# A change to a kernel

A Trainium2 kernel in Tile. Each change is traced through the code before it is run; then its result is given, and at the end why.

## The inputs

From the reference program:

~~~python
D_MODEL = 2048
BATCH = 1
SEQ = 256
DEPTH = 1
CTX_LEN = 256
GRID_W = 64
RW_HEAD = 64
RW_WIDTH = D_MODEL // 2
RW_HEADS = RW_WIDTH // RW_HEAD
DECAY_LORA = 64
AAA_LORA = 64
CONV_W = 3
GN_EPS = 64e-5
MLA_HEADS = 8
QK_NOPE = 128
QK_ROPE = 64
QK_DIM = QK_NOPE + QK_ROPE
V_HEAD = 128
MLA_WIDTH = MLA_HEADS * V_HEAD
Q_LORA = 512
KV_LORA = 256
ROPE_BASE = 10000.0
Q_BLOCK = 128
EPS = 1e-6
IN_WIDTHS = (3 * RW_WIDTH,
             RW_WIDTH,
             2 * DECAY_LORA,
             2 * AAA_LORA,
             Q_LORA,
             KV_LORA,
             QK_ROPE,
             MLA_WIDTH,
             2 * D_MODEL)
IN_WIDTH = sum(IN_WIDTHS)
kernel_name = "hybrid_rwkv7_mla_prefix_dit_block"
f32 = jnp.float32
_drawn_inputs = setup_inputs
def setup_inputs(seed: int = 0) -> dict:
    key = jax.random.key(seed)
    ks = iter(jax.random.split(key, 32))
    nrm = lambda shape, s: jax.random.normal(next(ks), shape, f32) * s
    D = D_MODEL
    conv_centre = jnp.array([0.0, 1.0, 0.0], f32)[None, :, None]
    return {
        "x": nrm((BATCH, SEQ, D), 1.0),
        "c": nrm((BATCH, D), 1.0),
        "ctx": nrm((BATCH, CTX_LEN, D), 1.0),
        "c_ctx": nrm((D,), 1.0),
        "norm_w": 1.0 + nrm((DEPTH, D), 0.05),
        "w_mod": nrm((DEPTH, D, 3 * D), 0.5 * D ** -0.5),
        "b_mod": nrm((DEPTH, 3 * D), 0.01),
        "w_in": nrm((DEPTH, D, IN_WIDTH), D ** -0.5),
        "conv_rkv": conv_centre + nrm((DEPTH, CONV_W, 3 * RW_WIDTH), 0.2),
        "w0": jax.random.uniform(next(ks), (DEPTH, 2, RW_WIDTH), f32, -4.0, 1.0),
        "w_decay_up": nrm((DEPTH, 2, DECAY_LORA, RW_WIDTH), 0.1 * DECAY_LORA ** -0.5),
        "a0": nrm((DEPTH, 2, RW_WIDTH), 0.5),
        "w_a_up": nrm((DEPTH, 2, AAA_LORA, RW_WIDTH), 0.5 * AAA_LORA ** -0.5),
        "k_k": 0.85 + nrm((DEPTH, RW_WIDTH), 0.05),
        "k_a": 1.0 + nrm((DEPTH, RW_WIDTH), 0.05),
        "r_k": nrm((DEPTH, RW_HEADS, RW_HEAD), 0.1),
        "ln_x_w": 1.0 + nrm((DEPTH, RW_WIDTH), 0.05),
        "ln_x_b": nrm((DEPTH, RW_WIDTH), 0.01),
        "q_norm_w": 1.0 + nrm((DEPTH, Q_LORA), 0.05),
        "w_uq": nrm((DEPTH, Q_LORA, MLA_HEADS * QK_DIM), Q_LORA ** -0.5),
        "kv_norm_w": 1.0 + nrm((DEPTH, KV_LORA), 0.05),
        "w_ukv": nrm((DEPTH, KV_LORA, MLA_HEADS * (QK_NOPE + V_HEAD)), KV_LORA ** -0.5),
        "q_gain": 1.0 + nrm((DEPTH, QK_DIM), 0.05),
        "k_gain": 1.0 + nrm((DEPTH, QK_DIM), 0.05),
        "w_branch_rwkv": nrm((DEPTH, RW_WIDTH, D), RW_WIDTH ** -0.5),
        "w_branch_mla": nrm((DEPTH, MLA_WIDTH, D), MLA_WIDTH ** -0.5),
        "w_out": nrm((DEPTH, D, D), D ** -0.5),
    }
def setup_inputs(seed=0):
    import zlib
    import numpy as np
    out = dict(_drawn_inputs(seed))
    spreads = {}
    factors = {'c_ctx': 2.721,
     'norm_w': 3.056,
     'b_mod': 6.903,
     'w_decay_up': 64.0,
     'k_k': 200.0,
     'k_a': 5.99,
     'ln_x_w': 189.801,
     'ln_x_b': 200.0,
     'q_norm_w': 33.243,
     'w_uq': 6.361,
     'kv_norm_w': 34.882,
     'q_gain': 34.015,
     'k_gain': 34.458}
    for name, (base, spread) in spreads.items():
        noise = np.random.default_rng([zlib.crc32(name.encode()), seed]).standard_normal(out[name].shape)
        drawn = base * np.exp(spread * noise) if base else spread * noise
        out[name] = __import__('jax').numpy.asarray(drawn.astype(out[name].dtype))
    for name, factor in factors.items():
        out[name] = (out[name] * factor).astype(out[name].dtype)
    return out
~~~

## The kernel

This version passes the check below. Parts that the changes do not touch are left out, as marked.

~~~python
import math
from contextlib import ExitStack
import concourse.bass as bass
import concourse.tile as tile
from concourse import mybir
from concourse._compat import with_exitstack
F32 = mybir.dt.float32
F32R = mybir.dt.float32r
I32 = mybir.dt.int32
AF = mybir.ActivationFunctionType
ALU = mybir.AluOpType
AX = mybir.AxisListType
P = 128
D = 2048
KT = D // P
T = 256
TT = 2 * T
NPAIR = 8
CH = 64
NCK = TT // CH
NU = NCK
C0 = math.exp(-0.5)
MAGIC = float(0x5F3759DF)
QK_SCALE = 192.0 ** -0.5
_CW = [("ident", 128), ("ones", 128), ("tri", 130), ("mq", 128), ("mr", 128),
       ("z16", 128), ("z32", 128), ("bones", 128), ("hsel", 2),
       ("hmean", 2), ("sel2", 2), ("cos", 64), ("sin", 64)]
CO = {}
# ... lines 29 to 32 left out
NCONST = _o
_VW = [("norm", 16), ("bsh", 16), ("bsc", 16), ("bg", 16), ("cr", 24), ("ck", 24), ("cv", 24),
       ("a0", 16), ("kk", 8), ("ka", 8), ("rk", 8), ("lnw", 8), ("lnb", 8),
       ("qn", 4), ("kvn", 2), ("qg", 1), ("kg", 1), ("c", 32)]
VO = {}
# ... lines 38 to 41 left out
NVEC = _o
NSP = 3
LAG = 2
ORD2 = ''
NS1 = 0
NWM = 11
PRE = 1
LW = 1
NW = 3
MGN = [5, 3, 3, 3, 3, 3, 3, 8]
BGU = 1.2
BGM = 1.0
BG0 = 20
M1 = 20
FPB = 1
HP = 500
HS = 1
PB = 1
PF = 1
TLS = False
ORD1 = 'PAD'
ENG = {'P': mybir.EngineType.PE, 'A': mybir.EngineType.Activation, 'D': mybir.EngineType.DVE, 'S': mybir.EngineType.SP}
@with_exitstack
# ... lines 65 to 84 left out
):
    nc = tc.nc
    V, S, E = nc.vector, nc.scalar, nc.tensor
    PSUM = bass.MemoryType.PSUM
    cst = ctx.enter_context(tc.tile_pool(name="cst", bufs=1))
    wp = ctx.enter_context(tc.tile_pool(name="wp", bufs=2))
    dram = ctx.enter_context(tc.tile_pool(name="dram", bufs=2, space=bass.MemoryType.DRAM))
    cc = cst.tile([P, NCONST], F32, name="cc")
    vv = cst.tile([P, NVEC], F32, name="vv")
    nc.sync.dma_start(vv, vecs)
    nc.sync.dma_start(cc, consts)
    def con(name):
        o, w = CO[name]
        return cc[:, o:o + w]
    def vec(name, i, n=1):
        o, w = VO[name]
        return vv[:, o + i:o + i + n]
    ident = con("ident")
    dv = cst.tile([P, 48], F32, name="dv")
# ... lines 104 to 107 left out
    hmh = cst.tile([P, KT, TT], F32R, name="hmh")
    hml = cst.tile([P, KT, TT], F32R, name="hml")
    wdT = cst.tile([65, 2, TT], F32, name="wdT")
    adT = cst.tile([P, TT], F32, name="adT")
    V.memset(wdT[64:65], 1.0)
    ssil = cst.tile([P, KT, 32], F32, name="ssil")
    def rsqrt(pool, out_ap, x, n, tag="rs"):
        y = pool.tile([P, n], F32, name="rs_y", tag=tag + "_y")
        z = pool.tile([P, n], F32, name="rs_z", tag=tag + "_z")
        V.tensor_scalar(z.bitcast(I32), x.bitcast(I32), 1, None, ALU.arith_shift_right)
        V.tensor_scalar(y.bitcast(I32), z.bitcast(I32), -1.0, MAGIC, ALU.mult, ALU.add)
        for i in range(3):
            V.scalar_tensor_tensor(z, y, -0.5, y, ALU.mult, ALU.mult)
            V.tensor_tensor(z, z, x, ALU.mult)
            V.scalar_tensor_tensor(out_ap if i == 2 else y, z, 1.5, y, ALU.add, ALU.mult)
    def split(src, n, hi, lo):
        S.copy(hi, src)
        V.tensor_tensor(lo, src, hi.bitcast(F32), ALU.subtract)
    def weights(src, n, pool=wp, bufs=NSP):
        w = wp.tile([P, n], F32, name="w", tag="w", bufs=NW)
        nc.sync.dma_start(w, src)
        for i in range(2):
            h = pool.tile([P, n // 2], F32R, name="wh", tag="wh", bufs=bufs)
            l = pool.tile([P, n // 2], F32R, name="wl", tag="wl", bufs=bufs)
            with tc.high_priority(HP):
                split(w[:, n // 2 * i:n // 2 * i + n // 2], n // 2, h, l)
            yield h, l
    def mm3(ps, ah, al, bh, bl, start, stop):
        E.matmul(ps, lhsT=ah, rhs=bh, start=start, stop=False)
        E.matmul(ps, lhsT=ah, rhs=bl, start=False, stop=False)
        E.matmul(ps, lhsT=al, rhs=bh, start=False, stop=stop)
    def conv(dst, ps, taps, j, n):
        S.activation(dst, ps, AF.Copy, scale=vec(taps, 8 + j))
        d3 = dst.rearrange("p (n t) -> p n t", t=T)
        p3 = ps.rearrange("p (n t) -> p n t", t=T)
        V.scalar_tensor_tensor(d3[:, :, 1:T], p3[:, :, 0:T - 1], vec(taps, j), d3[:, :, 1:T], ALU.mult, ALU.add)
        V.scalar_tensor_tensor(d3[:, :, 0:T - 1], p3[:, :, 1:T], vec(taps, 16 + j), d3[:, :, 0:T - 1], ALU.mult, ALU.add)
    ckv = {}
    cvs = ExitStack()
    cvp = cvs.enter_context(tc.tile_pool(name="cvp", bufs=2))
    with tc.tile_pool(name="p1", bufs=2) as p1, tc.tile_pool(name="pp1", bufs=1, space=PSUM) as pp1:
        cv2 = vec("c", 0, 32)
        st = p1.tile([P, 32], F32, name="st", bufs=1)
        S.activation(st, cv2, AF.Tanh, scale=0.5)
# ... lines 152 to 155 left out
        def mod_a(k):
            pm = pp1.tile([P, 512], F32, name="pm", tag="m", bufs=2)
            for r in range(4):
                wm = p1.tile([P, 4, 256], F32, name="wm", tag="wm", bufs=NWM)
                nc.sync.dma_start(wm, w_mod_ss[k][:, 4 * r:4 * r + 4])
                for g in range(4):
                    E.matmul(pm[32 * g:32 * g + 32, 0:256], lhsT=ssil[:, 4 * r + g], rhs=wm[:, g],
                             start=r == 0, stop=r == 3, tile_position=(0, 32 * g))
            part = p1.tile([P, 256], F32, name="part", tag="part")
            S.copy(part, pm[:, 0:256])
            pms[k], parts[k] = pm, part
        def mod_b(k):
            pm, part = pms.pop(k), parts.pop(k)
            for i in range(2):
                E.matmul(pm[:, 256 + 2 * i:258 + 2 * i], lhsT=part[:, 128 * i:128 * i + 128], rhs=con("sel2"),
                         start=True, stop=True)
            mod = p1.tile([P, 4], F32, name="mod", tag="mod", bufs=4)
            V.tensor_scalar(mod[:, 0:2], pm[:, 256:258], vec("bsh", k), None, ALU.add)
            V.tensor_scalar(mod[:, 2:4], pm[:, 258:260], vec("bsc", k), 1.0, ALU.add, ALU.add)
            V.tensor_scalar(mod[:, 2:4], mod[:, 2:4], vec("norm", k), None, ALU.mult)
            mods[k] = mod
# ... lines 177 to 179 left out
        xT = p1.tile([P, KT, TT], F32, name="xT", bufs=1)
        for q in range(4):
            nc.sync.dma_start(xT[:, 4 * q:4 * q + 4], xcT[:, 4 * q:4 * q + 4])
        pst = pp1.tile([P, TT], F32, name="pst", tag="a3")
        for k in range(KT):
            sq = p1.tile([P, TT], F32, name="sq", tag="sq", bufs=4)
# ... lines 186 to 192 left out
        sqs = p1.tile([P, TT], F32, name="sqs", tag="sq", bufs=4)
        S.copy(sqs, pst)
        pst = pp1.tile([P, TT], F32, name="pst", tag="a4")
        for i in range(4):
            E.matmul(pst[:, 2 * i:2 * i + 2], lhsT=sqs[:, 128 * i:128 * i + 128], rhs=con("ones")[:, 0:2], start=True, stop=True)
        ms = p1.tile([P, 8], F32, name="ms", bufs=1)
        V.tensor_scalar(ms, pst[:, 0:8], 1.0 / (32 * D), 1e-6, ALU.mult, ALU.add)
        rms = p1.tile([P, 8], F32, name="rms", bufs=1)
        rsqrt(p1, rms, ms, 8)
        pst = pp1.tile([P, TT], F32, name="pst", tag="a5")
        for i in range(4):
            dg = p1.tile([P, P], F32, name="dg")
            V.tensor_scalar(dg, ident, rms[:, 2 * i:2 * i + 1], None, ALU.mult)
            E.matmul(pst[:, 128 * i:128 * i + 128], lhsT=con("ones"), rhs=dg, start=True, stop=True)
        rsb = p1.tile([P, TT], F32, name="rsb", bufs=1)
        S.copy(rsb, pst)
        acc = [pp1.tile([P, TT], F32, name=f"a{i}", tag=f"a{i}") for i in range(6)]
        wks = {}
        def first(k, half):
            wh, wl = wks[k][half]
            for i in range(3 * half, 3 * half + 3):
                cs = slice(128 * (i % 3), 128 * (i % 3) + 128)
                mm3(acc[i], wh[:, cs], wl[:, cs], hmh[:, k], hml[:, k], k == 0, k == KT - 1)
        with (tc.manual_schedule(engines={ENG[c] for c in ORD1}) if ORD1 else ExitStack()):
            for k in range(KT + LAG):
# ... lines 218 to 223 left out
                if k < KT:
# ... lines 225 to 227 left out
                    hx = p1.tile([P, TT], F32, name="hx", tag="hx")
# ... lines 229 to 238 left out
        for p in range(2):
            ck = cvp.tile([P, TT], F32, name="ck", tag="ck")
            conv(ck, acc[2 + 2 * p], "ck", p, 2)
            cv = cvp.tile([P, TT], F32, name="cv", tag="cv")
            conv(cv, acc[3 + 2 * p], "cv", p, 2)
            ckv[p] = (ck, cv)
    pp = ctx.enter_context(tc.tile_pool(name="pp", bufs=2, space=PSUM))
    def proj_g(tile_i, n):
        ps = pp.tile([P, 512], F32, name="acc", tag="acc", bufs=2)
        for q in range(2):
            for i, (wh, wl) in enumerate(weights(w_proj[tile_i, q], 1024)):
                for k in range(4):
                    cs = slice(128 * k, 128 * k + 128)
                    kk = 8 * q + 4 * i + k
                    mm3(ps[:, 0:n], wh[:, cs], wl[:, cs], hmh[:, kk, 0:n], hml[:, kk, 0:n], kk == 0, kk == KT - 1)
                    if n > T or k % 2:
                        yield
        return ps[:, 0:n]
    def whole(g):
        while True:
            try:
                next(g)
            except StopIteration as e:
                return e.value
    def proj(tile_i, n):
        return whole(proj_g(tile_i, n))
    gT = cst.tile([P, KT], F32, name="gT")
    def gate_g(j):
        pm = pp.tile([P, 512], F32, name="acc", tag="acc", bufs=2)
        for q in range(2):
            wg = wp.tile([P, 8, P], F32, name="w", tag="w", bufs=NW)
            nc.sync.dma_start(wg, w_mod_g[j, q])
            for k in range(8):
                g = k % 4
                E.matmul(pm[32 * g:32 * g + 32, 0:P], lhsT=ssil[:, 8 * q + k], rhs=wg[:, k],
                         start=q == 0 and k < 4, stop=q == 1 and k >= 4, tile_position=(0, 32 * g))
            yield
        part = wp.tile([P, P], F32, name="gpart", bufs=1)
        S.copy(part, pm[:, 0:P])
        E.matmul(pm[:, 256:258], lhsT=part, rhs=con("sel2"), start=True, stop=True)
        V.tensor_scalar(gT[:, j:j + 1], pm[:, 256:257], vec("bg", j), None, ALU.add)
    dr1 = ctx.enter_context(tc.tile_pool(name="dr1", bufs=1, space=bass.MemoryType.DRAM))
    thd = dr1.tile([2 * KT, P, T], F32, name="thd")
    def merge_gate_g(i):
        ps = yield from proj_g(40 + i, T)
        th = wp.tile([P, T], F32, name="th", tag="th", bufs=2)
        S.activation(th, ps, AF.Tanh, scale=0.5)
        nc.sync.dma_start(thd[i], th)
    zmd = dr1.tile([8, P, T], F32, name="zmd")
    kvd = dr1.tile([P, 2, TT], F32, name="kvd")
    qdd = dr1.tile([P, 4, T], F32, name="qdd")
    krd = dr1.tile([64, TT], F32, name="krd")
    def zm_g(i):
        ps = yield from proj_g(16 + i, T)
        th = wp.tile([P, T], F32, name="th", tag="th", bufs=2)
        S.activation(th, ps, AF.Tanh, scale=0.5)
        V.scalar_tensor_tensor(th, th, 1.0, ps, ALU.add, ALU.mult)
        nc.sync.dma_start(zmd[i], th)
        done.add(("zm", i))
    done = set()
    def spill(dst, ps):
        th = wp.tile([P, T], F32, name="th", tag="th", bufs=2)
        t = th[0:dst.shape[0]]
        S.copy(t, ps)
        nc.sync.dma_start(dst, t)
    def kv_g(i):
        ps = yield from proj_g(76 + i, TT)
        for j in range(2):
            spill(kvd[:, i, T * j:T * j + T], ps[:, T * j:T * j + T])
    def q_g(i):
        spill(qdd[:, i], (yield from proj_g(72 + i, T)))
        done.add(("q", i))
    def kr_g():
        ps = pp.tile([P, 512], F32, name="acc", tag="acc", bufs=2)
        for i, (wh, wl) in enumerate(weights(w_kr, 1024)):
            for k in range(8):
                cs = slice(64 * k, 64 * k + 64)
                kk = 8 * i + k
                mm3(ps[0:64], wh[:, cs], wl[:, cs], hmh[:, kk], hml[:, kk], kk == 0, kk == KT - 1)
                yield
        for j in range(2):
            spill(krd[:, T * j:T * j + T], ps[0:64, T * j:T * j + T])
    def run(g, n=1):
        for _ in range(n):
            if g is not None and next(g, "end") == "end":
                return None
        return g
    def silu_gate(dst, ps, tmp):
        S.activation(tmp, ps, AF.Tanh, scale=0.5)
        V.scalar_tensor_tensor(dst, tmp, 1.0, ps, ALU.add, ALU.mult)
    orwd = dr1.tile([P, 8, T], F32, name="orwd")
    with tc.tile_pool(name="rw", bufs=1) as rw:
        WTs = []
        for i in range(2):
            WTs.append(rw.tile([P, 2, NU, CH], F32, name=f"WT{i}"))
            V.memset(WTs[i], 0.0)
        def mask(n):
            return con(n).rearrange("p (d t) -> p d t", d=2)
        mq, mr, z16, z32 = mask("mq"), mask("mr"), mask("z16"), mask("z32")
        hss = [slice(0, 64), slice(64, 128)]
        def t2(name):
            return rw.tile([P, 512], F32, name=name, tag="t2", bufs=3)
        def t1(name):
            return rw.tile([P, 256], F32, name=name, tag="t1", bufs=1)
        def t3(name):
            return rw.tile([P, 512], F32, name=name, tag="t3", bufs=3)
        def f1(name):
            return rw.tile([P, 256], F32, name=name, tag="f1", bufs=2)
        def wk():
            return pp.tile([P, 512], F32, name="wk", tag="wk", bufs=2)
        def lvp():
            return pp.tile([P, 512], F32, name="lv", tag="lv", bufs=2)
        def chp():
            return pp.tile([P, 512], F32, name="chp", tag="ch", bufs=2)
        def v4(t):
            return t.rearrange("p (d c t) -> p d c t", d=2, c=4)
        def u4(t):
            return t.rearrange("p (d c) t -> p d c t", d=2)
        ES = 264
        def ecols(t, o0, o1):
            st = ES + o1 - o0
            return t[:, o0:o0 + 2 * st].rearrange("p (d x) -> p d x", d=2)[:, :, 0:260].rearrange(
                "p d (c t) -> p d c t", t=65)[:, :, :, 0:64]
        crs, gzs, kks, bons, halves = {}, {}, {}, {}, {}
        def bg_k(p):
            ck = cvp.tile([P, TT], F32, name="ck", tag="ck")
            conv(ck, (yield from proj_g(3 * 8 + p, TT)), "ck", p, 2)
            cv = cvp.tile([P, TT], F32, name="cv", tag="cv")
            conv(cv, (yield from proj_g(4 * 8 + p, TT)), "cv", p, 2)
            ckv[p] = (ck, cv)
        def bg_r(p):
            cr = rw.tile([P, T], F32, name="cr", bufs=2)
            conv(cr, (yield from proj_g(p, T)), "cr", p, 1)
            crs[p] = cr
        def bg_z(p):
            gz = rw.tile([P, T], F32, name="gz", bufs=2)
            ps = yield from proj_g(8 + p, T)
            silu_gate(gz, ps, rw.tile([P, T], F32, name="gzt"))
            gzs[p] = gz
        def unit_keys(p):
            ck, cv = ckv[p]
            sq = t2("sq")
            S.activation(sq, ck, AF.Square, scale=vec("kk", p))
            ps = wk()
            for i in range(4):
                E.matmul(ps[:, 2 * i:2 * i + 2], lhsT=sq[:, 128 * i:128 * i + 128], rhs=con("hsel"), start=True, stop=True)
            nrm = rw.tile([P, 8], F32, name="nrm")
            V.tensor_scalar(nrm, ps[:, 0:8], 1e-12, None, ALU.add)
            rn = rw.tile([P, 8], F32, name="rn")
            rsqrt(rw, rn, nrm, 8)
            rnb = t2("rnb")
            V.tensor_copy(rnb.rearrange("p (a c) -> p a c", c=CH), rn.unsqueeze(2).to_broadcast([P, 8, CH]))
            yield
            ps = wk()
            for i in range(4):
                E.transpose(ps[:, 128 * i:128 * i + 128], rnb[:, 128 * i:128 * i + 128], ident)
            kk = rw.tile([P, TT], F32, name="kk")
            V.scalar_tensor_tensor(kk, ck, vec("kk", p), ps, ALU.mult, ALU.mult)
            kks[p] = kk
        def front(h):
            p, lat = h // 2, h % 2
            if not lat:
                yield from unit_keys(p)
                yield
            ck, cv = ckv[p]
            kk, cr = kks[p], crs.get(p)
            t0 = 0 if lat else T
            WT = WTs[lat]
            ts = slice(t0, t0 + T)
            wu = rw.tile([65, 2, P], F32, name="wu", tag="wu")
            au = rw.tile([P, 2, P], F32, name="au", tag="au")
            nc.sync.dma_start(wu, wup[p])
            nc.sync.dma_start(au, aup[p])
            def dirs(ap):
                return ap.rearrange("p (c t) -> p c t", t=CH).unsqueeze(1).to_broadcast([P, 2, 4, CH])
# ... lines 414 to 421 left out
            yield
# ... lines 423 to 432 left out
            yield
            Ep = rw.tile([P, 2 * ES + 8], F32, name="Ep")
            En = rw.tile([P, 2 * ES + 8], F32, name="En")
            for d in range(2):
# ... lines 437 to 443 left out
                yield
# ... lines 445 to 447 left out
            Q = rw.tile([P, 2, 4, na, CH], F32, name="QR" if lat else "Qc")
# ... lines 449 to 452 left out
            BK = rw.tile([P, 8, 2, CH], F32, name="BK")
            BK5 = BK.rearrange("p (d c) a t -> p d c a t", d=2)
            for g in range(2):
# ... lines 456 to 458 left out
                V.tensor_tensor(BK5[hs, :, :, 1 - g], v4(km)[hs], ecols(En, 1, 0)[hs], ALU.mult)
            if lat:
                V.tensor_tensor(Q[:, :, :, 1], dirs(cr), ecols(Ep, 1, 0), ALU.mult)
            AQ = rw.tile([P, 2, 8, CH], F32, name="AQ", bufs=2)
            AQd = AQ.rearrange("p h (d c) t -> p h d c t", d=2)
            AR = rw.tile([P, 2, 2, 4, CH], F32, name="AR") if lat else None
            nb = 4 // na
            for cp in range(na):
                for g in range(2):
# ... lines 468 to 474 left out
                    V.tensor_tensor(AQd[:, g, :, cs], pv[:, :, :, 0], mq.unsqueeze(2).to_broadcast([P, 2, nb, CH]), ALU.mult)
                    if lat:
                        V.tensor_tensor(AR[:, g, :, cs], pv[:, :, :, 1], mr.unsqueeze(2).to_broadcast([P, 2, nb, CH]), ALU.mult)
                    yield
            dl = dram.tile([8, 8, 16, 16], F32, name="dl", tag="dl")
# ... lines 480 to 483 left out
            ln = rw.tile([64, 16, 16], F32, name="ln", tag="ln")
            nc.sync.dma_start(ln.rearrange("p r c -> p (r c)"), dl.rearrange("u h r c -> (u h) (r c)"))
            with tc.high_priority(HS):
                X = rw.tile([64, 16, 16], F32, name="X")
                V.tensor_copy(X[0:32], ln[0:32])
                V.tensor_copy(X[32:64], ln[32:64].rearrange("p r c -> p c r"))
                pr = rw.tile([64, 16, 16], F32, name="pr", tag="ln")
# ... lines 491 to 496 left out
                wt = rw.tile([64, 2, 16, 16], F32, name="wt")
                XT = X.rearrange("p r c -> p c r")
# ... lines 499 to 502 left out
            dw = dram.tile([2, 8, 8, 16, 16], F32, name="dw", tag="dw")
            nc.sync.dma_start(dw.rearrange("w u h r c -> (u h) w (r c)"), wt.rearrange("p w r c -> p w (r c)"))
            WTu = WT.rearrange("p w u t -> p (w u) t")
# ... lines 506 to 510 left out
            rho = rw.tile([P, 10], F32, name="rho", bufs=2)
# ... lines 512 to 519 left out
            if lat:
# ... lines 521 to 523 left out
                ps = wk()
                E.matmul(ps[:, 0:T], lhsT=con("bones"), rhs=kms, start=True, stop=True)
                bon = rw.tile([P, T], F32, name="bon", bufs=2)
                V.tensor_tensor(bon, cv[:, 0:T], ps[:, 0:T], ALU.mult)
                bons[p] = bon
                yield
            UV = rw.tile([P, 2, 8, CH], F32, name="UV", bufs=2)
# ... lines 531 to 535 left out
            for g in range(2):
                dst = hss[1 - g]
                for b in range(2):
                    src = pv[hss[b], :, 64 * g:64 * g + 64].unsqueeze(1).to_broadcast([64, 2, 2, CH])
                    if b == 0:
                        S.copy(UV6[dst, g, :, :, b], src)
                    else:
                        V.tensor_copy(UV6[dst, g, :, :, b], src)
            yield
            BKT = rw.tile([P, 8, P], F32, name="BKT", bufs=2)
            for i in range(2):
# ... lines 547 to 550 left out
                yield
            halves[h] = (Q, AQ, AR, UV, BKT, rho)
        state = {}
        def back(h):
            p, lat = h // 2, h % 2
            Q, AQ, AR, UV, BKT, rho = halves.pop(h)
            WT = WTs[lat]
            def lev(fn):
                ps = lvp()
                for u in range(8):
                    for g in range(2):
                        fn(ps[hss[g], 64 * u:64 * u + 64], hss[g], g, u)
                return v4(ps)
            def msk(z):
                return z.unsqueeze(2).to_broadcast([P, 2, 4, CH])
            def blk(t, hs, u):
                return t[hs, 64 * u:64 * u + 64]
            Z = t3("Z")
            ps = lev(lambda o, hs, g, u: E.matmul(o, lhsT=AQ[hs, g, u], rhs=WT[hs, 1, u], start=True, stop=True))
            V.tensor_tensor(v4(Z), ps, msk(z16), ALU.mult)
            yield
            AV = rw.tile([P, 8, CH], F32, name="AV")
            ps = lvp()
            for u in range(8):
                for g in range(2):
                    E.matmul(ps[hss[g], 64 * u:64 * u + 64], lhsT=AQ[hss[1 - g], g, u], rhs=UV[hss[1 - g], g, u],
                             start=True, stop=True)
            S.copy(u4(AV), v4(ps))
            yield
            T1 = t3("T1")
            ps = lev(lambda o, hs, g, u: E.matmul(o, lhsT=WT[hs, 0, u], rhs=blk(Z, hs, u), start=True, stop=True))
            V.tensor_tensor(v4(T1), u4(WT[:, 1]), ps, ALU.add)
            yield
            W1 = t3("W1")
            ps = lev(lambda o, hs, g, u: E.matmul(o, lhsT=blk(Z, hs, u), rhs=WT[hs, 0, u], start=True, stop=True))
            V.tensor_tensor(v4(W1), u4(WT[:, 0]), ps, ALU.add)
            yield
# ... lines 588 to 590 left out
            yield
            W2 = rw.tile([P, 8, CH], F32, name="W2", bufs=2)
            ps = lev(lambda o, hs, g, u: E.matmul(o, lhsT=blk(Z2, hs, u), rhs=blk(W1, hs, u), start=True, stop=True))
            V.tensor_tensor(u4(W2), v4(W1), ps, ALU.add)
            yield
            M = state.get(p)
            if lat:
                Y = rw.tile([P, 8, CH], F32, name="Y")
                Ml = rw.tile([P, P], F32, name="Mn", tag="Mn", bufs=2)
# ... lines 600 to 602 left out
                M = Ml
            for s in range(4):
# ... lines 605 to 609 left out
                if M is not None and not last:
                    Mr = rw.tile([P, P], F32, name="Mr")
# ... lines 612 to 614 left out
                xs = rw.tile([P, 2, CH], F32, name="xs", bufs=2)
                if M is None:
                    V.tensor_copy(xs, AV[:, usl])
                else:
# ... lines 619 to 624 left out
                    yield
# ... lines 626 to 636 left out
                yield
                if not last:
# ... lines 639 to 643 left out
                    Mn = rw.tile([P, P], F32, name="Mn", tag="Mn", bufs=2)
# ... lines 645 to 660 left out
                if not last:
                    M = Mn
                yield
            state[p] = M
            if not lat:
                return
            y = f1("y")
            V.tensor_tensor(y.rearrange("p (c t) -> p c t", t=CH), Y[:, 0:4], Y[:, 4:8], ALU.add)
            ps = chp()
            E.matmul(ps[:, 0:T], lhsT=con("bones"), rhs=y, start=True, stop=True)
            V.scalar_tensor_tensor(y, ps[:, 0:T], -1.0 / CH, y, ALU.mult, ALU.add)
            ysq = f1("ysq")
            S.activation(ysq, y, AF.Square)
            yield
# ... lines 675 to 677 left out
            va = rw.tile([P, 4], F32, name="va")
            V.tensor_scalar(va, ps[:, 0:4], 64e-5, None, ALU.add)
            rv = rw.tile([P, 4], F32, name="rv")
# ... lines 681 to 683 left out
            yield
# ... lines 685 to 692 left out
            yield
        def background():
            yield from bg_r(0)
            yield from bg_z(0)
            for p in range(NPAIR):
                if p + 1 < NPAIR:
                    if p + 1 not in ckv:
                        yield from bg_k(p + 1)
                    yield from bg_r(p + 1)
                    yield from bg_z(p + 1)
                yield from gate_g(2 * p)
                yield from gate_g(2 * p + 1)
                for _ in range(MGN[p]):
                    if extra:
                        yield from extra.pop(0)
            while extra:
                yield from extra.pop(0)
        extra = [merge_gate_g(i) for i in range(M1)] + [kv_g(i) for i in range(2)] + [kr_g()] + \
            [q_g(i) for i in range(4)] + [zm_g(i) for i in range(8)] + [merge_gate_g(i) for i in range(M1, 2 * KT)]
        bg = background()
        ord2 = ExitStack()
        if ORD2:
            ord2.enter_context(tc.manual_schedule(engines={ENG[c] for c in ORD2}))
        due = 0.0
        for h in range(2 * NPAIR + 1):
            p = h // 2
            if h < 2 * NPAIR:
                while p not in ckv or (h % 2 and p not in crs):
                    next(bg)
            f = front(h) if h < 2 * NPAIR else None
            b = back(h - 1) if h else None
            while f is not None or b is not None:
                with tc.high_priority(PB):
                    b = run(b)
                with tc.high_priority(PF):
                    f = run(f, FPB)
                due += BGU
                while due >= 1:
                    due -= 1
                    next(bg, None)
        ord2.close()
        while ("q", 3) not in done:
            next(bg)
    cvs.close()
    late = ctx.enter_context(tc.tile_pool(name="late", bufs=1))
    obh = {1: late.tile([P, 8, T], F32R, name="obh1")}
    obl = {1: late.tile([P, 8, T], F32R, name="obl1")}
    with tc.tile_pool(name="ml", bufs=2) as ml:
        gb = ml.tile([P, 128], F32, name="gb", bufs=1)
# ... lines 742 to 746 left out
        def wk():
            return pp.tile([P, 512], F32, name="wk", tag="wk", bufs=2)
        def big():
            return pp.tile([P, 512], F32, name="lv", tag="lv", bufs=2)
        def sco():
            return pp.tile([P, 512], F32, name="chp", tag="ch", bufs=2)
        def rope(dst, src, i, nh):
            s4 = src.rearrange("p n (h a f) -> p n h a f", h=2, a=2)
            d4 = dst.rearrange("p n (h a f) -> p n h a f", h=2, a=2)
            tm = ml.tile([P, 2, 2, 2, 16], F32, name="ropet", tag="ropet")
            c_, s_ = cos3[:, i], sin3[:, i]
            for n in range(nh):
                for a in range(2):
                    V.tensor_tensor(tm[:, n, :, a], s4[:, n, :, 1 - a], s_, ALU.mult)
                    V.tensor_tensor(d4[:, n, :, a], s4[:, n, :, a], c_, ALU.mult)
                V.tensor_tensor(d4[:, n, :, 0], d4[:, n, :, 0], tm[:, n, :, 0], ALU.subtract)
                V.tensor_tensor(d4[:, n, :, 1], d4[:, n, :, 1], tm[:, n, :, 1], ALU.add)
        ss = ml.tile([P, 16], F32, name="ss", bufs=1)
        rs = ml.tile([P, 8], F32, name="rs", bufs=1)
        rs2 = ml.tile([P, 8], F32, name="rs2", bufs=1)
        junk = ml.tile([P, 192], F32, name="junk", bufs=1)
        kr = ml.tile([P, 4, 64], F32, name="kr", bufs=1)
        krr = ml.tile([P, 2, 64], F32, name="krr", bufs=1)
        kvh = ml.tile([P, 2, TT], F32R, name="kvh", bufs=1)
        kvl = ml.tile([P, 2, TT], F32R, name="kvl", bufs=1)
        qnh = ml.tile([P, 4, T], F32R, name="qnh", bufs=1)
        qnl = ml.tile([P, 4, T], F32R, name="qnl", bufs=1)
        def down():
            kvr = ml.tile([P, 2, TT], F32, name="kvr", tag="raw")
            nc.sync.dma_start(kvr, kvd)
            krw = ml.tile([64, TT], F32, name="krw", bufs=1)
            nc.sync.dma_start(krw, krd)
            qdr = ml.tile([P, 4, T], F32, name="qdr", tag="raw")
            nc.sync.dma_start(qdr, qdd)
            pss = wk()
            for k in range(2):
                sq = ml.tile([P, TT], F32, name="sq", tag="Pm")
# ... lines 784 to 787 left out
            sq = ml.tile([P, TT], F32, name="sq", tag="Pm")
# ... lines 789 to 792 left out
            for j in range(2):
                sq = ml.tile([P, 2, T], F32, name="sq", tag="Pm")
# ... lines 795 to 800 left out
            st = ml.tile([P, 40], F32, name="st", bufs=1)
# ... lines 802 to 827 left out
        def up(hp):
# ... lines 829 to 836 left out
            qf = ml.tile([P, 2, 2, 192], F32, name="qf", bufs=1)
            sq = ml.tile([P, 16], F32, name="sqs")
# ... lines 839 to 843 left out
            vf = ml.tile([P, 4, 2, 128], F32, name="vf")
            kf = ml.tile([P, 4, 2, 128], F32, name="kf", bufs=1)
# ... lines 846 to 860 left out
            rq = ml.tile([P, 12], F32, name="rq")
            rsqrt(ml, rq, sq[:, 0:12], 12)
            rk = ml.tile([P, 8], F32, name="rk")
# ... lines 864 to 867 left out
            qT = ml.tile([P, 2, T], F32, name="qT")
            qrT = ml.tile([P, T], F32, name="qrT")
            qr = ml.tile([P, 2, 2, 64], F32, name="qr")
            qg = ml.tile([P, 2, 2, 64], F32, name="qgt", bufs=1)
# ... lines 872 to 884 left out
            kT = ml.tile([P, 2, TT], F32, name="kT")
            krT = ml.tile([P, TT], F32, name="krT")
            krh = ml.tile([P, 4, 2, 64], F32, name="krh", bufs=1)
# ... lines 888 to 903 left out
        def attend(hp):
            qT, qrT, kT, krT, vf, rq = ups.pop(hp)
            for h in range(2):
                hh = 2 * hp + h
                gm = ml.tile([P, T], F32, name="gm")
# ... lines 909 to 912 left out
                PT = ml.tile([P, 4, T], F32, name="PT")
                pend = []
                for i in range(2):
# ... lines 916 to 920 left out
                    st = ml.tile([P, 4], F32, name="sm")
                    V.tensor_reduce(st[:, 0:1], psc, AX.X, ALU.max)
                    V.scalar_tensor_tensor(st[:, 1:2], st[:, 0:1], -1.0, sc, ALU.mult, ALU.mult)
                    Pm = ml.tile([P, TT], F32, name="Pm", tag="Pm")
# ... lines 925 to 939 left out
                og = ml.tile([P, T], F32, name="og")
# ... lines 941 to 943 left out
        due = 0.0
# ... lines 945 to 954 left out
    mg = ctx.enter_context(tc.tile_pool(name="mg", bufs=2))
    obh[0] = mg.tile([P, 8, T], F32R, name="obh0", bufs=1)
    obl[0] = mg.tile([P, 8, T], F32R, name="obl0", bufs=1)
    orw = mg.tile([P, 8, T], F32, name="orw", bufs=1)
# ... lines 959 to 962 left out
    for _ in bg:
        pass
    mh = mg.tile([P, KT, T], F32R, name="mh", bufs=1)
    ml_ = mg.tile([P, KT, T], F32R, name="mlo", bufs=1)
    for j in range(KT):
        tm = []
        for b in range(2):
            th = mg.tile([P, T], F32, name=f"gth{b}")
            nc.sync.dma_start(th, thd[16 * b + j])
            ps = pp.tile([P, 512], F32, name="chp", tag="ch", bufs=2)
# ... lines 973 to 976 left out
            t = mg.tile([P, T], F32, name=f"gt{b}")
# ... lines 978 to 982 left out
    for cb in range(4):
        cs = slice(512 * cb, 512 * cb + 512)
        pg = pp.tile([P, 512], F32, name="wk", tag="wk", bufs=2)
        for j in range(4):
            dg = mg.tile([P, P], F32, name="dg")
            V.tensor_scalar(dg, ident, gT[:, 4 * cb + j:4 * cb + j + 1], None, ALU.mult)
            E.matmul(pg[:, 128 * j:128 * j + 128], lhsT=con("ones"), rhs=dg, start=True, stop=True)
        gx = mg.tile([P, 512], F32, name="gx", bufs=1)
        S.copy(gx, pg)
        tg = ("ch", "lv")[cb % 2]
        po = [pp.tile([P, 512], F32, name=tg, tag=tg, bufs=2) for i in range(2)]
# ... lines 994 to 999 left out
        for i in range(2):
            xr = mg.tile([P, 512], F32, name="xr")
            nc.sync.dma_start(xr, xn[128 * i:128 * i + 128, cs])
            o = mg.tile([P, 512], F32, name="o")
# ... lines 1004 to 1006 left out
def _constants():
# ... lines 1008 to 1017 left out
    S, Tq = s[:, None], s[None, :]
    two = lambda a, b: np.tile(np.concatenate([a, b], 1).astype(f), (2, 1))
# ... lines 1020 to 1041 left out
    def ptile(v):
        return v.reshape(-1, P).T
# ... lines 1044 to 1090 left out
_INS = ["xcT", "xn", "consts", "vecs", "gains", "w_mod_ss", "w_mod_g", "w_first", "w_proj",
        "w_kr", "wup", "aup", "w_uq", "w_ukv", "w_br", "w_out"]
def kernel(**inputs):
# ... lines 1094 to 1101 left out
    for name in _INS:
        a = laid[name]
        arrays[f"in_{name}"] = a
        args.append(nc.dram_tensor(f"in_{name}", a.shape, _mybir.dt.from_np(a.dtype), kind="ExternalInput").ap())
    args.append(nc.dram_tensor("out_0", (T, D), F32, kind="ExternalOutput").ap())
# ... lines 1107 to 1111 left out
~~~

## The check

Each version is built for the chip and then run in the instruction-level simulator with its race detector on. The run must end, and the outputs must be finite and agree with the reference within bounds. A version can fail by a data race, a semaphore race, a deadlock, NaN or inf, wrong values, a read of memory that it has not written, or a refusal by the build. The simulator fills memory that was never written with NaN and refuses most reads of bytes that still belong to an earlier tile. Tile gives a tile its slot at its first write; tiles of one tag take their slots in the order in which the code first writes them, while other ready work may be reordered; a deadlock over slots is found when the kernel is built.

## Change 1, to the kernel above

~~~diff
--- before.py
+++ after.py
@@ -42,7 +42,11 @@
 NVEC = _o
 NSP = 3
 LAG = 2
-ORD2 = ''
+ORD2 = 'P'
+LANES = 20.0
+LATX = 0.0
+LATM = 1.0
+BGR = 1
 NS1 = 0
 NWM = 11
 PRE = 1
@@ -61,6 +65,24 @@
 TLS = False
 ORD1 = 'PAD'
 ENG = {'P': mybir.EngineType.PE, 'A': mybir.EngineType.Activation, 'D': mybir.EngineType.DVE, 'S': mybir.EngineType.SP}
+class Tensor:
+    def __init__(self, engine):
+        self.engine = engine
+        self.t = 0.0
+    def matmul(self, out, lhsT, rhs, **kw):
+        n = math.prod(rhs.shape[1:])
+        if lhsT.dtype == F32R:
+            c = n
+        else:
+            c = 4 * n
+            if lhsT.shape[0] <= 64 and math.prod(lhsT.shape[1:]) <= 64:
+                c /= 2
+            c = max(c, 100)
+        self.t += c / 2400
+        return self.engine.matmul(out, lhsT=lhsT, rhs=rhs, **kw)
+    def transpose(self, *a):
+        self.t += 0.13
+        return self.engine.transpose(*a)
 @with_exitstack
 def hybrid_block(
     ctx: ExitStack,
@@ -84,7 +106,7 @@
     out: bass.AP,
 ):
     nc = tc.nc
-    V, S, E = nc.vector, nc.scalar, nc.tensor
+    V, S, E = nc.vector, nc.scalar, Tensor(nc.tensor)
     PSUM = bass.MemoryType.PSUM
     cst = ctx.enter_context(tc.tile_pool(name="cst", bufs=1))
     wp = ctx.enter_context(tc.tile_pool(name="wp", bufs=2))
@@ -359,7 +381,7 @@
             st = ES + o1 - o0
             return t[:, o0:o0 + 2 * st].rearrange("p (d x) -> p d x", d=2)[:, :, 0:260].rearrange(
                 "p d (c t) -> p d c t", t=65)[:, :, :, 0:64]
-        crs, gzs, kks, bons, halves = {}, {}, {}, {}, {}
+        crs, gzs, kks, bons, halves, lanes_end = {}, {}, {}, {}, {}, {}
         def bg_k(p):
             ck = cvp.tile([P, TT], F32, name="ck", tag="ck")
             conv(ck, (yield from proj_g(3 * 8 + p, TT)), "ck", p, 2)
@@ -379,6 +401,7 @@
             ck, cv = ckv[p]
             sq = t2("sq")
             S.activation(sq, ck, AF.Square, scale=vec("kk", p))
+            yield 1.0
             ps = wk()
             for i in range(4):
                 E.matmul(ps[:, 2 * i:2 * i + 2], lhsT=sq[:, 128 * i:128 * i + 128], rhs=con("hsel"), start=True, stop=True)
@@ -388,7 +411,7 @@
             rsqrt(rw, rn, nrm, 8)
             rnb = t2("rnb")
             V.tensor_copy(rnb.rearrange("p (a c) -> p a c", c=CH), rn.unsqueeze(2).to_broadcast([P, 8, CH]))
-            yield
+            yield 3.8
             ps = wk()
             for i in range(4):
                 E.transpose(ps[:, 128 * i:128 * i + 128], rnb[:, 128 * i:128 * i + 128], ident)
@@ -399,7 +422,6 @@
             p, lat = h // 2, h % 2
             if not lat:
                 yield from unit_keys(p)
-                yield
             ck, cv = ckv[p]
             kk, cr = kks[p], crs.get(p)
             t0 = 0 if lat else T
@@ -419,7 +441,7 @@
             sg = t2("sg")
             S.activation(sg, ps, AF.Tanh, scale=0.5)
             S.activation(sg, sg, AF.Copy, scale=0.5, bias=0.5)
-            yield
+            yield 0.0
             ps = wk()
             for d in range(2):
                 E.matmul(ps[:, T * d:T * d + T], lhsT=au[:, d], rhs=adT[:, ts], start=True, stop=True)
@@ -430,7 +452,7 @@
             V.tensor_scalar(km, th, hka[:, p:p + 1], oka[:, p:p + 1], ALU.mult, ALU.add)
             V.tensor_tensor(v4(km), v4(km), dirs(ck[:, ts]), ALU.mult)
             V.scalar_tensor_tensor(v4(th), v4(th), 1.0, dirs(kk[:, ts]), ALU.add, ALU.mult)
-            yield
+            yield 1.0
             Ep = rw.tile([P, 2 * ES + 8], F32, name="Ep")
             En = rw.tile([P, 2 * ES + 8], F32, name="En")
             for d in range(2):
@@ -441,7 +463,9 @@
                 sgn = -C0 if d == 0 else C0
                 S.activation(Ep[:, ES * d:ES * d + 260], ps[:, 0:260], AF.Exp, scale=sgn)
                 S.activation(En[:, ES * d:ES * d + 260], ps[:, 0:260], AF.Exp, scale=-sgn)
-                yield
+                if d == 0:
+                    yield 0.0
+            yield "free"
             Ep3 = [Ep[:, ES * d:ES * d + 260].rearrange("p (c t) -> p c t", t=65) for d in range(2)]
             En3 = [En[:, ES * d:ES * d + 260].rearrange("p (c t) -> p c t", t=65) for d in range(2)]
             na = 2 if lat else 1
@@ -459,6 +483,7 @@
                 V.tensor_tensor(BK5[hs, :, :, 1 - g], v4(km)[hs], ecols(En, 1, 0)[hs], ALU.mult)
             if lat:
                 V.tensor_tensor(Q[:, :, :, 1], dirs(cr), ecols(Ep, 1, 0), ALU.mult)
+            yield 4.7
             AQ = rw.tile([P, 2, 8, CH], F32, name="AQ", bufs=2)
             AQd = AQ.rearrange("p h (d c) t -> p h d c t", d=2)
             AR = rw.tile([P, 2, 2, 4, CH], F32, name="AR") if lat else None
@@ -475,7 +500,7 @@
                     V.tensor_tensor(AQd[:, g, :, cs], pv[:, :, :, 0], mq.unsqueeze(2).to_broadcast([P, 2, nb, CH]), ALU.mult)
                     if lat:
                         V.tensor_tensor(AR[:, g, :, cs], pv[:, :, :, 1], mr.unsqueeze(2).to_broadcast([P, 2, nb, CH]), ALU.mult)
-                    yield
+                    yield 0.4
             dl = dram.tile([8, 8, 16, 16], F32, name="dl", tag="dl")
             for g in range(2):
                 for b in range(4):
@@ -502,6 +527,7 @@
                 S.copy(wt[32:64, 0], XT[32:64])
             dw = dram.tile([2, 8, 8, 16, 16], F32, name="dw", tag="dw")
             nc.sync.dma_start(dw.rearrange("w u h r c -> (u h) w (r c)"), wt.rearrange("p w r c -> p w (r c)"))
+            lanes_end[h] = E.t + LANES
             WTu = WT.rearrange("p w u t -> p (w u) t")
             for g in range(2):
                 for b in range(4):
@@ -521,12 +547,13 @@
                 kms = t1("kms")
                 V.tensor_tensor(kms, km[:, 0:T], km[:, T:TT], ALU.add)
                 V.scalar_tensor_tensor(kms, cr, vec("rk", p), kms, ALU.mult, ALU.mult)
+                yield 1.0
                 ps = wk()
                 E.matmul(ps[:, 0:T], lhsT=con("bones"), rhs=kms, start=True, stop=True)
                 bon = rw.tile([P, T], F32, name="bon", bufs=2)
                 V.tensor_tensor(bon, cv[:, 0:T], ps[:, 0:T], ALU.mult)
                 bons[p] = bon
-                yield
+                yield 0.2
             UV = rw.tile([P, 2, 8, CH], F32, name="UV", bufs=2)
             ps = wk()
             for i in range(2):
@@ -541,14 +568,14 @@
                         S.copy(UV6[dst, g, :, :, b], src)
                     else:
                         V.tensor_copy(UV6[dst, g, :, :, b], src)
-            yield
+            yield 0.2
             BKT = rw.tile([P, 8, P], F32, name="BKT", bufs=2)
             for i in range(2):
                 ps = wk()
                 for j in range(4):
                     E.transpose(ps[:, 128 * j:128 * j + 128], BK[:, 4 * i + j].rearrange("p a t -> p (a t)"), ident)
                 S.copy(BKT[:, 4 * i:4 * i + 4].rearrange("p a t -> p (a t)"), ps)
-                yield
+                yield 0.2
             halves[h] = (Q, AQ, AR, UV, BKT, rho)
         state = {}
         def back(h):
@@ -568,7 +595,7 @@
             Z = t3("Z")
             ps = lev(lambda o, hs, g, u: E.matmul(o, lhsT=AQ[hs, g, u], rhs=WT[hs, 1, u], start=True, stop=True))
             V.tensor_tensor(v4(Z), ps, msk(z16), ALU.mult)
-            yield
+            yield 0.0
             AV = rw.tile([P, 8, CH], F32, name="AV")
             ps = lvp()
             for u in range(8):
@@ -576,23 +603,23 @@
                     E.matmul(ps[hss[g], 64 * u:64 * u + 64], lhsT=AQ[hss[1 - g], g, u], rhs=UV[hss[1 - g], g, u],
                              start=True, stop=True)
             S.copy(u4(AV), v4(ps))
-            yield
+            yield 0.5
             T1 = t3("T1")
             ps = lev(lambda o, hs, g, u: E.matmul(o, lhsT=WT[hs, 0, u], rhs=blk(Z, hs, u), start=True, stop=True))
             V.tensor_tensor(v4(T1), u4(WT[:, 1]), ps, ALU.add)
-            yield
+            yield 0.0
             W1 = t3("W1")
             ps = lev(lambda o, hs, g, u: E.matmul(o, lhsT=blk(Z, hs, u), rhs=WT[hs, 0, u], start=True, stop=True))
             V.tensor_tensor(v4(W1), u4(WT[:, 0]), ps, ALU.add)
-            yield
+            yield 0.4
             Z2 = t3("Z2")
             ps = lev(lambda o, hs, g, u: E.matmul(o, lhsT=AQ[hs, g, u], rhs=blk(T1, hs, u), start=True, stop=True))
             V.tensor_tensor(v4(Z2), ps, msk(z32), ALU.mult)
-            yield
+            yield 1.2
             W2 = rw.tile([P, 8, CH], F32, name="W2", bufs=2)
             ps = lev(lambda o, hs, g, u: E.matmul(o, lhsT=blk(Z2, hs, u), rhs=blk(W1, hs, u), start=True, stop=True))
             V.tensor_tensor(u4(W2), v4(W1), ps, ALU.add)
-            yield
+            yield 1.2
             M = state.get(p)
             if lat:
                 Y = rw.tile([P, 8, CH], F32, name="Y")
@@ -622,7 +649,7 @@
                         for g in range(2):
                             E.matmul(px[hss[g], cs], lhsT=Q[hss[g], d, cks[d], 0], rhs=M[hss[g], cs], start=True, stop=True)
                     V.tensor_tensor(xs, px[:, 0:128].rearrange("p (d t) -> p d t", d=2), AV[:, usl], ALU.add)
-                    yield
+                    yield 0.7
                 pu = chp()
                 for d in range(2):
                     cs = slice(64 * d, 64 * d + 64)
@@ -634,7 +661,7 @@
                         S.copy(UV[hss[g], g, usl], src)
                     else:
                         V.tensor_copy(UV[hss[g], g, usl], src)
-                yield
+                yield 0.7
                 if not last:
                     pm = chp()
                     for d in range(2):
@@ -660,18 +687,22 @@
                     S.copy(Y[:, usl], py[:, 0:128].rearrange("p (d t) -> p d t", d=2))
                 if not last:
                     M = Mn
-                yield
+                yield 0.5
             state[p] = M
-            if not lat:
-                return
+            if lat:
+                finals.append(final(p, Y))
+        finals = []
+        def final(p, Y):
+            yield 0.3
             y = f1("y")
             V.tensor_tensor(y.rearrange("p (c t) -> p c t", t=CH), Y[:, 0:4], Y[:, 4:8], ALU.add)
+            yield 0.8
             ps = chp()
             E.matmul(ps[:, 0:T], lhsT=con("bones"), rhs=y, start=True, stop=True)
             V.scalar_tensor_tensor(y, ps[:, 0:T], -1.0 / CH, y, ALU.mult, ALU.add)
             ysq = f1("ysq")
             S.activation(ysq, y, AF.Square)
-            yield
+            yield 1.4
             ps = chp()
             for i in range(2):
                 E.matmul(ps[:, 2 * i:2 * i + 2], lhsT=ysq[:, 128 * i:128 * i + 128], rhs=con("hmean"), start=True, stop=True)
@@ -681,7 +712,7 @@
             rsqrt(rw, rv, va, 4, "rf")
             rvb = f1("rvb")
             V.tensor_copy(rvb.rearrange("p (a c) -> p a c", c=CH), rv.unsqueeze(2).to_broadcast([P, 4, CH]))
-            yield
+            yield 3.8
             ps = chp()
             for i in range(2):
                 E.transpose(ps[:, 128 * i:128 * i + 128], rvb[:, 128 * i:128 * i + 128], ident)
@@ -690,46 +721,79 @@
             V.tensor_tensor(y, y, bons[p], ALU.add)
             V.scalar_tensor_tensor(y, gzs[p], 0.5, y, ALU.mult, ALU.mult)
             nc.sync.dma_start(orwd[:, p], y)
-            yield
-        def background():
-            yield from bg_r(0)
-            yield from bg_z(0)
-            for p in range(NPAIR):
-                if p + 1 < NPAIR:
-                    if p + 1 not in ckv:
-                        yield from bg_k(p + 1)
-                    yield from bg_r(p + 1)
-                    yield from bg_z(p + 1)
-                yield from gate_g(2 * p)
-                yield from gate_g(2 * p + 1)
-                for _ in range(MGN[p]):
-                    if extra:
-                        yield from extra.pop(0)
-            while extra:
-                yield from extra.pop(0)
+        def main_tasks():
+            yield (lambda: True), bg_r(0)
+            yield (lambda: True), bg_z(0)
+            for p in range(1, NPAIR):
+                if p > 1:
+                    yield (lambda p=p: fronts > 2 * p - 3), bg_k(p)
+                yield (lambda p=p: backs > 2 * p - 3 and not finals), bg_r(p)
+                yield (lambda: True), bg_z(p)
         extra = [merge_gate_g(i) for i in range(M1)] + [kv_g(i) for i in range(2)] + [kr_g()] + \
             [q_g(i) for i in range(4)] + [zm_g(i) for i in range(8)] + [merge_gate_g(i) for i in range(M1, 2 * KT)]
+        for j in range(KT):
+            extra.insert(2 * j, gate_g(j))
+        def background():
+            todo = list(main_tasks())
+            while todo or extra:
+                if todo and todo[0][0]():
+                    task = todo.pop(0)[1]
+                elif extra:
+                    task = extra.pop(0)
+                else:
+                    yield False
+                    continue
+                for _ in task:
+                    yield True
+                yield True
         bg = background()
+        fronts, backs = 0, 0
+        def front_chain():
+            nonlocal fronts
+            for h in range(2 * NPAIR):
+                p = h // 2
+                yield (lambda: p in ckv and (h % 2 == 0 or p in crs))
+                for s_ in front(h):
+                    if s_ == "free":
+                        yield (lambda: backs >= h - 1)
+                    else:
+                        yield s_
+                fronts += 1
+        def back_chain():
+            nonlocal backs
+            for h in range(2 * NPAIR):
+                yield (lambda: fronts > h and E.t >= lanes_end[h])
+                yield from back(h)
+                backs += 1
+        chains = [[back_chain(), 0.0, None], [front_chain(), 0.0, None]]
         ord2 = ExitStack()
         if ORD2:
             ord2.enter_context(tc.manual_schedule(engines={ENG[c] for c in ORD2}))
-        due = 0.0
-        for h in range(2 * NPAIR + 1):
-            p = h // 2
-            if h < 2 * NPAIR:
-                while p not in ckv or (h % 2 and p not in crs):
-                    next(bg)
-            f = front(h) if h < 2 * NPAIR else None
-            b = back(h - 1) if h else None
-            while f is not None or b is not None:
-                with tc.high_priority(PB):
-                    b = run(b)
-                with tc.high_priority(PF):
-                    f = run(f, FPB)
-                due += BGU
-                while due >= 1:
-                    due -= 1
+        E.t = 0.0
+        while chains or finals:
+            if finals and not any(c[0] is finals[0] for c in chains):
+                chains.append([finals[0], E.t, None])
+            for c in chains:
+                if c[2] is not None and c[2]():
+                    c[2] = None
+                    c[1] = max(c[1], E.t)
+                if c[2] is None and E.t >= c[1]:
+                    r = next(c[0], "end")
+                    if r == "end":
+                        chains.remove(c)
+                        if finals and c[0] is finals[0]:
+                            finals.pop(0)
+                    elif callable(r):
+                        c[2] = r
+                    else:
+                        c[1] = E.t + LATX + LATM * r
+                    break
+            else:
+                t = E.t
+                for _ in range(BGR):
                     next(bg, None)
+                if E.t == t:
+                    E.t += 0.2
         ord2.close()
         while ("q", 3) not in done:
             next(bg)
~~~

### Trace

1. Hunks in order.
 - Constants: `ORD2 = 'P'` turns on `tc.manual_schedule` for PE; `LANES`, `LATX`, `LATM`, `BGR` are new.
 - `class Tensor` wraps `nc.tensor` and keeps a Python time `t`.
 - `E = Tensor(nc.tensor)`.
 - `lanes_end` is a new dict.
 - `unit_keys`, `front` and `back` yield numbers, a `"free"` marker appears after the Ep/En exponentials, and there are extra yields.
 - The tail of `back` becomes `final(p, Y)`: tags f1, ch, Y, bon, gz.
 - `background` takes conditions from `main_tasks`; `gate_g` moves into `extra`.
 - A loop over `chains` replaces the paired front/back loop. No tile shape, bufs or operand changes.

2. Wrapper. Every printed call has the form `E.matmul(out, lhsT=..., rhs=..., start=..., stop=...)`, some with `tile_position`; all fit `matmul(self, out, lhsT, rhs, **kw)`. `E.transpose(a, b, ident)` fits `*a`. `rhs.shape` and `lhsT.dtype` are ordinary AP attributes. For `rhs=hmh[:, kk, 0:n]` with n = 256, c = 256. For a 64x64 level block, 256/2 = 128 cycles. The arithmetic only moves `E.t` and reaches no instruction. The class sits above `@with_exitstack`, so the decorator still meets its function. Closed for the printed calls.

3. Can a bare `yield` reach `LATM * r`? Printed yields in `unit_keys` become 1.0 and 3.8; in `front` 0.0, 1.0, 0.0, "free", 4.7, 0.4, 1.0, 0.2, 0.2, 0.2; in `back` 0.0, 0.5, 0.0, 0.4, 1.2, 1.2, then 0.7, 0.7, 0.5; in `final` 0.3, 0.8, 1.4, 3.8. The old yield after `unit_keys` is deleted. "free" is caught by `if s_ == "free"`. Parts of both bodies are left out, so an unseen yield is not judged.

4. Closures. `main_tasks` reads `fronts` and `backs`, set by `fronts, backs = 0, 0` before the first `next(bg)`. The `nonlocal` statements name variables of the same enclosing function. The lambdas in `front_chain` read `h` and `p` only while that generator is suspended, so the values are current. `chains.remove(c)` is followed by `break`. Names resolve.

5. Python progress.
 - Start: front 0 needs `ckv[0]`, made in phase 1. Back 0 waits for `fronts > 0 and E.t >= lanes_end[0]`. Front 1 needs `crs[0]`, first in `todo`.
 - p = 2: `bg_k(2)` needs fronts > 1, `bg_r(2)` needs backs > 1 and no finals; backs 0 and 1 need only fronts 0 and 1.
 - Middle, p = 4: `bg_k(4)` needs fronts ≥ 6, and front 5 needs `crs[2]`, an earlier task. `bg_r(4)` needs backs ≥ 6, which fronts 0 to 5 feed.
 - Last, p = 7: backs ≥ 12.
 When nothing emits PE work, `E.t += 0.2` moves the clock. `final(7)` is picked up by `while chains or finals`. The loop ends.

6. Slot order with PE fixed to code order. Question: does a first write come in the code before the last use of the tile whose slot it must take? That can be a build deadlock. If no tag does, the earliest unscheduled instruction always has its slot, whatever the other engines reorder. The tags shared by interleaved streams decide.

7. Single-stream tags. `wk`, `t2`, `kk`, `Ep`, `En`, `dl`, `dw`, `ln` belong to the front chain; `lv`, `t3`, `Mn`, `xs` to the back chain; `acc`, `w`, `wh`, `wl`, `th` to the background, whose tasks run one after another. The order inside each stream is unchanged, so interleaving cannot increase the live count.

8. `ch`, two slots, used by both back and final. In `final` each `ps = chp()` is consumed before the next yield: the `bones` product by `V.scalar_tensor_tensor(y, ps...)`, the `hmean` product by `va`, the transpose output before the function ends. In `back`, px is read before `yield 0.7`, pu by the UV copies before the next yield, and py by the Y copy before `yield 0.5`. No printed ch tile crosses a yield, so the streams do not add live tiles.

9. Front against back. QR, Qc, AR and each `WTs[lat]` have one buffer; AQ, UV, BKT and rho have two. For h = 5 the guard is `backs >= 4`, so backs 0 to 3 are emitted and back(3), the last user of QR, WTs[1] and the older AQ/UV slot, is finished. For h = 15 the guard is backs ≥ 14, covering back 13. The printed first writes of Q, AQ, UV and BKT follow `yield "free"`. What precedes it, such as wu, au, sg and Ep, is read only by fronts, already emitted. Closed by `yield (lambda: backs >= h - 1)`.

10. `ck`/`cv`, two buffers. `bg_k(p)` takes the slot of p-2; its last reader is front 2p-3. `fronts > 2 * p - 3` means fronts 0 to 2p-3 have ended. Closed.

11. `cr` and `gz`, two buffers. `bg_r(p)` starts only with `backs > 2 * p - 3 and not finals`. `finals.append(final(p, Y))` runs inside `back`, before `backs += 1`, so back 2p-3 cannot look finished while final(p-2) is unlisted. An empty list therefore means final(p-2) has read `gzs[p-2]`. `bg_z(p)` is next in `todo`, after that check.

12. Is `gzs[p]` set before `final(p)` reads it? Front 2p+1 needs `crs[p]`; then `bg_z(p)` is the next task, with condition True. About 5 us of PE work (16·3·256/2400) is needed, while back 2p+1 waits 20 us after `lanes_end` is set and then runs its own delays. The background is called whenever no chain is eligible, so it has ample turns; no KeyError is expected.

13. `Y`, one buffer, has no explicit guard. Final(p) reads Y about 0.3 us after it starts; the next writer is back 2p+3, after all of back 2p+2, whose four steps and levels carry roughly 10 us of waits. During those waits final(p) is eligible. `bon` has two buffers: bon(p+2) is written in front 2p+5 after "free" with backs ≥ 2p+4, two whole backs after final(p) began, against about 6 us of waits in it. `Y` holds by time margin, `bon` also by the guard of step 11, since front 2p+5 needs `crs[p+2]`, and Tile would order the accesses in any case.

14. `f1`, two buffers: y and ysq are live, and rvb is first written after the `hmean` matmul that last reads ysq. Only one final is in `chains` at a time, because `finals[0]` alone is appended.

15. Gates. The 16 `gate_g` go to positions 0, 2, ..., 30 of `extra`, ahead of every `q_g`; `while ("q", 3) not in done` therefore completes gT, and `for _ in bg: pass` drains the remainder. The later background calls are left out.

16. Arithmetic, operands and dependences are those of the passing version; only issue order and priorities differ, with semaphores from Tile. No SBUF or PSUM tile is added, so no space sum is needed. The riskiest new access is front h writing Q, AQ, UV and WT while backs lag, closed by `backs >= h - 1`; next is Y read in the deferred `final`, closed by the length of back 2p+2. Residual doubt lies in the left-out lines. The forecast is a pass.

Verdict before the run: it passes the check (chance of passing: 87 in 100).

### Result

The version passed the check.

## Why change 1 passed

A near version produced NaN or inf:

~~~text
NonfiniteError: orwd_1296 has 32768 nan elements, 25%
~~~

From that version to this one:

~~~diff
--- before.py
+++ after.py
@@ -771,5 +771,5 @@
             ord2.enter_context(tc.manual_schedule(engines={ENG[c] for c in ORD2}))
         E.t = 0.0
-        while chains:
+        while chains or finals:
             if finals and not any(c[0] is finals[0] for c in chains):
                 chains.append([finals[0], E.t, None])
~~~

The near version breaks at the end of the scheduling loop. The change moves the tail of `back` into `final(p, Y)`, and only that generator issues `nc.sync.dma_start(orwd[:, p], y)`.

After the last `yield 0.5` of `back(15)`, one `next` call runs `finals.append(final(p, Y))`, then `backs += 1`, then ends `back_chain`. So `chains.remove(c)` and `break` follow before `final(7)` has been put in `chains`. The front chain has already ended, because `back(15)` needs `fronts > 15`.

With `while chains:` the loop stops with `final(7)` unstarted, and `orwd[:, 7]` is never written. `while chains or finals:` gives one more trip, on which `chains.append([finals[0], E.t, None])` takes it in.

The near run fits: one slice `orwd[:, p]` has 128·256 = 32768 elements, the count in the message. Its 25% implies 131072 elements, half of `orwd`; likely that is the extent of the access tested, but the reading lines are left out. The rule that unwritten memory is NaN is the check's; the lost write follows from the code. Earlier, the tail stood inside `back` itself, so `back` could not end before it.

On a chip. No chip run of this version is shown, and a pass in the simulator leaves that open.

The trace in hindsight. The forecast was right. Step 5 decided it with "`final(7)` is picked up by `while chains or finals`", though it did not show that the append and the chain's end fall in one `next` call. Step 16 ranked the `backs >= h - 1` guard as riskiest; the near run shows another weak point.

Step 7 has a false sentence: "The order inside each stream is unchanged" does not hold for the background, where `gate_g` moves into `extra` and `extra` tasks run while a main task waits on its condition. Its conclusion for the tags it lists stands, because the background's tasks still run one after another. Recounted: 16·3·256/2400 is 5.12, the yields in `final` sum to 6.3, and those printed for a non-lat back to 10.2.

Step 12, and step 13 for `Y`, rest on time margins in `E.t`; the pass settles them for this schedule only. Step 13's "Tile would order the accesses in any case" is too strong: by step 6, a first write placed in the code before the last use of the older tile can be a build deadlock. Steps 3, 8 and 9 lean partly on left-out lines, which the pass settles for the simulator.

To carry over. When work is deferred from a generator into a list that a scheduling loop drains, check the loop's last trip: if the final append and the producer's end fall in one `next` call and no other chain is left, a loop condition that tests only the chains leaves that work unstarted; testing the list as well takes it in.
